# Moving the branch-merge accumulator from SBUF to DRAM, with the last branch's up-projections placed in the closing phase

A Trainium2 kernel in Tile, reviewed for correctness before it was run.

## The reference

~~~python
import math
import jax, jax.numpy as jnp
from jax import lax
import numpy as np
D_MODEL = 1024
BATCH = 1
SEQ = 512
DEPTH = 1
N_MEM = 256
N_BRANCH = 5
E_BRANCH = D_MODEL // 2
E_A = E_BRANCH
E_B = E_BRANCH
E_C = E_BRANCH
E_D = E_BRANCH
E_M = E_BRANCH
CONF_WIDTH = 31
H_B = 8
DH_B = E_B // H_B
SB_BLOCK = 128
H_C = 4
DH_C = E_C // H_C
MLSTM_CHUNK = 64
SHORT_CONV = 4
NB_D = 8
BW_D = E_D // NB_D
LRU_C = 8.0
H_M = 4
DH_M = E_M // H_M
EPS = 1e-6
SECTION_SIZES = (E_A, E_A, E_A,
                 E_B, E_B, E_B, E_B,
                 E_C, E_C, E_C, H_C, H_C, E_C, E_C,
                 E_D, E_D,
                 E_M, E_M,
                 N_BRANCH * D_MODEL)
N_IN = sum(SECTION_SIZES)
kernel_name = 'hybrid_gated_parallel_mixers'
def rmsnorm(x, g):
    xf = x.astype(jnp.float32)
    y = xf * lax.rsqrt(jnp.mean(xf * xf, axis=-1, keepdims=True) + EPS)
    return (y * g.astype(jnp.float32)).astype(x.dtype)
def layernorm(x, g, b):
    xf = x.astype(jnp.float32)
    mu = jnp.mean(xf, axis=-1, keepdims=True)
    var = jnp.mean(jnp.square(xf - mu), axis=-1, keepdims=True)
    y = (xf - mu) * lax.rsqrt(var + EPS)
    return (y * g.astype(jnp.float32) + b.astype(jnp.float32)).astype(x.dtype)
def causal_dwconv(x, w, b):
    k = w.shape[0]
    c = x.shape[-1]
    y = lax.conv_general_dilated(x, w.astype(x.dtype)[:, None, :], window_strides=(1,),
                                 padding=((k - 1, 0),),
                                 dimension_numbers=('NWC', 'WIO', 'NWC'),
                                 feature_group_count=c)
    return y + b.astype(x.dtype)
def stick_breaking_attention(q, k, v):
    b, s, h, d = q.shape
    scale = d ** -0.5
    qf, kf, vf = (t.astype(jnp.float32).transpose(0, 2, 1, 3) for t in (q, k, v))
    outs = []
    for blk in range(s // SB_BLOCK):
        q0 = blk * SB_BLOCK
        tk = q0 + SB_BLOCK
        z = jnp.einsum('bhqd,bhkd->bhqk', qf[:, :, q0:tk], kf[:, :, :tk]) * scale
        t_pos = q0 + jnp.arange(SB_BLOCK)[:, None]
        s_pos = jnp.arange(tk)[None, :]
        strict = s_pos < t_pos
        log_keep = jnp.where(strict, jax.nn.log_sigmoid(-z), 0.0)
        later = lax.cumsum(log_keep, axis=3, reverse=True) - log_keep
        w = jnp.where(strict, jnp.exp(jax.nn.log_sigmoid(z) + later), 0.0)
        outs.append(jnp.einsum('bhqk,bhkd->bhqd', w, vf[:, :, :tk]))
    o = jnp.concatenate(outs, axis=2)
    return o.transpose(0, 2, 1, 3).astype(q.dtype)
def mlstm_chunkwise(q, k, v, i_pre, log_f):
    b, s, h, d = q.shape
    L = MLSTM_CHUNK
    nc = s // L
    def chunks(t):
        t = t.astype(jnp.float32).reshape(b, nc, L, h, *t.shape[3:])
        return jnp.moveaxis(t, (1, 3), (0, 2))
    qc, kc, vc = chunks(q), chunks(k) * (d ** -0.5), chunks(v)
    ic, fc = chunks(i_pre), chunks(log_f)
    causal = jnp.tril(jnp.ones((L, L), dtype=bool))
    def step(carry, inp):
        c_mat, n_vec, m_prev = carry
        qb, kb, vb, ib, fb = inp
        bcum = jnp.cumsum(fb, axis=-1)
        d_log = jnp.where(causal, bcum[..., :, None] - bcum[..., None, :] + ib[..., None, :], -jnp.inf)
        inter = bcum + m_prev[..., None]
        m_t = jnp.maximum(inter, jnp.max(d_log, axis=-1))
        w_intra = jnp.exp(d_log - m_t[..., None])
        w_inter = jnp.exp(inter - m_t)
        scores = jnp.einsum('bhtd,bhsd->bhts', qb, kb) * w_intra
        num = (jnp.einsum('bhts,bhsd->bhtd', scores, vb)
               + w_inter[..., None] * jnp.einsum('bhvk,bhtk->bhtv', c_mat, qb))
        den = jnp.sum(scores, axis=-1) + w_inter * jnp.einsum('bhk,bhtk->bht', n_vec, qb)
        h_t = num / jnp.maximum(jnp.abs(den), jnp.exp(-m_t))[..., None]
        b_last = bcum[..., -1]
        w_log = b_last[..., None] - bcum + ib
        m_new = jnp.maximum(b_last + m_prev, jnp.max(w_log, axis=-1))
        w_state = jnp.exp(w_log - m_new[..., None])
        decay = jnp.exp(b_last + m_prev - m_new)
        c_new = decay[..., None, None] * c_mat + jnp.einsum('bhs,bhsv,bhsk->bhvk', w_state, vb, kb)
        n_new = decay[..., None] * n_vec + jnp.einsum('bhs,bhsk->bhk', w_state, kb)
        return (c_new, n_new, m_new), h_t
    init = (jnp.zeros((b, h, d, d), jnp.float32), jnp.zeros((b, h, d), jnp.float32),
            jnp.zeros((b, h), jnp.float32))
    _, hs = lax.scan(step, init, (qc, kc, vc, ic, fc))
    return jnp.moveaxis(hs, (0, 2), (1, 3)).reshape(b, s, h, d)
def rg_lru(x, w_a, b_a, w_x, b_x, lam):
    b, s, e = x.shape
    xf = x.astype(jnp.float32)
    xb = xf.reshape(b, s, NB_D, BW_D)
    r = jax.nn.sigmoid(jnp.einsum('bsnc,ncd->bsnd', xb, w_a.astype(jnp.float32)).reshape(b, s, e) + b_a)
    i = jax.nn.sigmoid(jnp.einsum('bsnc,ncd->bsnd', xb, w_x.astype(jnp.float32)).reshape(b, s, e) + b_x)
    log_a = LRU_C * r * jax.nn.log_sigmoid(lam.astype(jnp.float32))
    a = jnp.exp(log_a)
    u = jnp.sqrt(-jnp.expm1(2.0 * log_a)) * (i * xf)
    def combine(c1, c2):
        return (c1[0] * c2[0], c2[0] * c1[1] + c2[1])
    _, hs = lax.associative_scan(combine, (a, u), axis=1)
    return hs.astype(x.dtype)
def memory_attention(q, mem_n, w_mkv):
    b, s, _ = q.shape
    kv = mem_n @ w_mkv
    mk, mv = jnp.split(kv, 2, axis=-1)
    qh = q.reshape(b, s, H_M, DH_M).astype(jnp.float32)
    kh = mk.reshape(b, -1, H_M, DH_M).astype(jnp.float32)
    vh = mv.reshape(b, -1, H_M, DH_M).astype(jnp.float32)
    p = jax.nn.softmax(jnp.einsum('bshd,bmhd->bhsm', qh, kh) * (DH_M ** -0.5), axis=-1)
    o = jnp.einsum('bhsm,bmhd->bshd', p, vh)
    return o.reshape(b, s, E_M).astype(q.dtype)
def hybrid_layer(x, mem, norm_g, w_in, b_in, a_conv_w, a_conv_b, a_ln_g, a_ln_b,
                 c_conv_w, c_conv_b, c_f_bias, c_hn_g, d_conv_w, d_conv_b,
                 d_wa, d_ba, d_wx, d_bx, d_lambda, mem_norm_g, w_mkv, w_up, w_out):
    b, s, _ = x.shape
    h = rmsnorm(x, norm_g)
    proj = h @ w_in + b_in
    split_points = [int(v) for v in np.cumsum(SECTION_SIZES)[:-1]]
    (a_val, a_glu, a_z,
     b_q, b_k, b_v, b_z,
     c_q, c_k, c_v, c_i, c_f, c_o, c_z,
     d_x, d_z,
     m_q, m_z,
     gate_logits) = jnp.split(proj, split_points, axis=-1)
    u = a_val * jax.nn.sigmoid(a_glu)
    u = layernorm(causal_dwconv(u, a_conv_w, a_conv_b), a_ln_g, a_ln_b)
    y_a = jax.nn.silu(u) * jax.nn.silu(a_z)
    y_b = stick_breaking_attention(b_q.reshape(b, s, H_B, DH_B), b_k.reshape(b, s, H_B, DH_B),
                                   b_v.reshape(b, s, H_B, DH_B)).reshape(b, s, E_B)
    y_b = y_b * jax.nn.silu(b_z)
    qk = jax.nn.silu(causal_dwconv(jnp.concatenate([c_q, c_k], axis=-1), c_conv_w, c_conv_b))
    cq, ck = jnp.split(qk, 2, axis=-1)
    log_f = jax.nn.log_sigmoid((c_f + c_f_bias).astype(jnp.float32))
    hc = mlstm_chunkwise(cq.reshape(b, s, H_C, DH_C), ck.reshape(b, s, H_C, DH_C),
                         c_v.reshape(b, s, H_C, DH_C), c_i, log_f)
    mu = jnp.mean(hc, axis=-1, keepdims=True)
    var = jnp.mean(jnp.square(hc - mu), axis=-1, keepdims=True)
    hc = ((hc - mu) * lax.rsqrt(var + EPS)).reshape(b, s, E_C) * c_hn_g.astype(jnp.float32)
    y_c = hc.astype(x.dtype) * jax.nn.sigmoid(c_o) * jax.nn.silu(c_z)
    y_d = rg_lru(causal_dwconv(d_x, d_conv_w, d_conv_b), d_wa, d_ba, d_wx, d_bx, d_lambda)
    y_d = y_d * jax.nn.silu(d_z)
    y_m = memory_attention(m_q, rmsnorm(mem, mem_norm_g), w_mkv) * jax.nn.silu(m_z)
    gates = jax.nn.sigmoid(gate_logits).reshape(b, s, N_BRANCH, D_MODEL)
    merged = jnp.zeros_like(x)
    for n, y in enumerate((y_a, y_b, y_c, y_d, y_m)):
        merged = merged + gates[:, :, n] * (y @ w_up[n])
    return x + merged @ w_out
def setup_inputs(seed: int = 0) -> dict:
    key = jax.random.key(seed)
    ks = jax.random.split(key, 32)
    f32 = jnp.float32
    def nrm(k, shape, scale):
        return jax.random.normal(k, shape, f32) * scale
    u = jax.random.uniform(ks[20], (DEPTH, E_D), f32, minval=0.9, maxval=0.999)
    p = u ** (1.0 / LRU_C)
    d_lambda = jnp.log(p) - jnp.log1p(-p)
    return {
        'x': nrm(ks[0], (BATCH, SEQ, D_MODEL), 1.0),
        'mem': nrm(ks[1], (BATCH, N_MEM, D_MODEL), 1.0),
        'norm_g': 1.0 + nrm(ks[2], (DEPTH, D_MODEL), 0.02),
        'w_in': nrm(ks[3], (DEPTH, D_MODEL, N_IN), D_MODEL ** -0.5),
        'b_in': nrm(ks[4], (DEPTH, N_IN), 0.02),
        'a_conv_w': nrm(ks[5], (DEPTH, CONF_WIDTH, E_A), CONF_WIDTH ** -0.5),
        'a_conv_b': nrm(ks[6], (DEPTH, E_A), 0.02),
        'a_ln_g': 1.0 + nrm(ks[7], (DEPTH, E_A), 0.02),
        'a_ln_b': nrm(ks[8], (DEPTH, E_A), 0.02),
        'c_conv_w': nrm(ks[9], (DEPTH, SHORT_CONV, 2 * E_C), SHORT_CONV ** -0.5),
        'c_conv_b': nrm(ks[10], (DEPTH, 2 * E_C), 0.02),
        'c_f_bias': jnp.linspace(3.0, 6.0, H_C, dtype=f32)[None, :] + nrm(ks[11], (DEPTH, H_C), 0.1),
        'c_hn_g': 1.0 + nrm(ks[12], (DEPTH, E_C), 0.02),
        'd_conv_w': nrm(ks[13], (DEPTH, SHORT_CONV, E_D), SHORT_CONV ** -0.5),
        'd_conv_b': nrm(ks[14], (DEPTH, E_D), 0.02),
        'd_wa': nrm(ks[15], (DEPTH, NB_D, BW_D, BW_D), BW_D ** -0.5),
        'd_ba': nrm(ks[16], (DEPTH, E_D), 0.02),
        'd_wx': nrm(ks[17], (DEPTH, NB_D, BW_D, BW_D), BW_D ** -0.5),
        'd_bx': nrm(ks[18], (DEPTH, E_D), 0.02),
        'd_lambda': d_lambda,
        'mem_norm_g': 1.0 + nrm(ks[21], (DEPTH, D_MODEL), 0.02),
        'w_mkv': nrm(ks[22], (DEPTH, D_MODEL, 2 * E_M), D_MODEL ** -0.5),
        'w_up': nrm(ks[23], (DEPTH, N_BRANCH, E_BRANCH, D_MODEL), E_BRANCH ** -0.5),
        'w_out': nrm(ks[24], (DEPTH, D_MODEL, D_MODEL), D_MODEL ** -0.5),
        'final_norm_g': 1.0 + nrm(ks[25], (D_MODEL,), 0.02),
    }
def reference(x, mem, norm_g, w_in, b_in, a_conv_w, a_conv_b, a_ln_g, a_ln_b,
              c_conv_w, c_conv_b, c_f_bias, c_hn_g, d_conv_w, d_conv_b,
              d_wa, d_ba, d_wx, d_bx, d_lambda, mem_norm_g, w_mkv, w_up, w_out,
              final_norm_g):
    for l in range(DEPTH):
        x = hybrid_layer(x, mem, norm_g[l], w_in[l], b_in[l], a_conv_w[l], a_conv_b[l],
                         a_ln_g[l], a_ln_b[l], c_conv_w[l], c_conv_b[l], c_f_bias[l], c_hn_g[l],
                         d_conv_w[l], d_conv_b[l], d_wa[l], d_ba[l], d_wx[l], d_bx[l], d_lambda[l],
                         mem_norm_g[l], w_mkv[l], w_up[l], w_out[l])
    return rmsnorm(x, final_norm_g)
_first_inputs = setup_inputs
def setup_inputs(seed=0):
    import zlib
    import numpy as np
    out = dict(_first_inputs(seed))
    spreads = {}
    factors = {'norm_g': 4.581,
     'a_conv_b': 7.554,
     'a_ln_g': 8.0,
     'a_ln_b': 8.0,
     'c_conv_b': 8.0,
     'c_hn_g': 8.0,
     'd_ba': 8.0,
     'd_bx': 8.0,
     'mem_norm_g': 8.0,
     'final_norm_g': 2.802}
    for name, (base, spread) in spreads.items():
        noise = np.random.default_rng([zlib.crc32(name.encode()), seed]).standard_normal(out[name].shape)
        drawn = base * np.exp(spread * noise) if base else spread * noise
        out[name] = __import__('jax').numpy.asarray(drawn.astype(out[name].dtype))
    for name, factor in factors.items():
        out[name] = (out[name] * factor).astype(out[name].dtype)
    return out
_narrow_inputs = setup_inputs
def setup_inputs(seed=0):
    out = dict(_narrow_inputs(seed))
    wider = {'a_ln_g': 6.92,
     'a_ln_b': 7.27,
     'c_conv_b': 12.0,
     'c_hn_g': 7.72,
     'd_conv_b': 10.22,
     'd_ba': 9.68,
     'd_bx': 8.88,
     'final_norm_g': 3.17}
    for name, times in wider.items():
        mean = out[name].mean()
        out[name] = (mean + times * (out[name] - mean)).astype(out[name].dtype)
    return out
_drawn_inputs = setup_inputs
def setup_inputs(seed=0):
    import zlib
    import numpy as np
    out = dict(_drawn_inputs(seed))
    spreads = {}
    factors = {}
    for name, (base, spread) in spreads.items():
        noise = np.random.default_rng([zlib.crc32(name.encode()), seed]).standard_normal(out[name].shape)
        drawn = base * np.exp(spread * noise) if base else spread * noise
        out[name] = __import__('jax').numpy.asarray(drawn.astype(out[name].dtype))
    for name, factor in factors.items():
        out[name] = (out[name] * factor).astype(out[name].dtype)
    return out
~~~

## The kernel before

This version passed the check below.

Parts that the change does not touch are left out, as marked.

~~~python
from contextlib import ExitStack
import numpy as np
import concourse.bass as bass
import concourse.tile as tile
from concourse import mybir
from concourse.masks import make_identity
F32 = mybir.dt.float32
F32R = mybir.dt.float32r
AF = mybir.ActivationFunctionType
ALU = mybir.AluOpType
AX = mybir.AxisListType
PSUM = bass.MemoryType.PSUM
P = 128
S = 512
D = 1024
NK = D // P
NMEM = 256
E = 512
NE = E // P
EPS = 1e-6
NT = S // P
A_VAL, A_GLU, A_Z = 0, 512, 1024
B_Q, B_K, B_V, B_Z = 1536, 2048, 2560, 3072
C_Q, C_K, C_V, C_I, C_O, C_Z = 3584, 4096, 4608, 5120, 5128, 5640
D_X, D_Z = 6152, 6664
M_Q, M_Z = 7176, 7688
GATES = 8200
CM = [s + P * i for s in (A_VAL, A_GLU, A_Z, B_Q, B_K, B_Z, C_Q, C_K, C_O, C_Z, D_X, D_Z, M_Q, M_Z)
      for i in range(NE)] + [GATES + P * i for i in range(5 * NK)]
CM_INDEX = {c: i for i, c in enumerate(CM)}
_off = {}
_n = 0
for _name, _w in (("b_in", len(CM)), ("norm_g", NK), ("mem_g", NK), ("a_w", NE * 31), ("a_b", NE),
                  ("a_lg", NE), ("a_lb", NE), ("c_w", 8 * 4), ("c_b", 8), ("c_hn", NE),
                  ("d_w", NE * 4), ("d_b", NE), ("d_ba", NE), ("d_bx", NE), ("lam", NE)):
    _off[_name] = _n
    _n += _w
NCOLS = _n
NROW = 1024 + 8 + 4
TRI = {0: (0, 0, 512), 1: (1, 0, 384), 3: (1, 384, 128), 2: (2, 0, 256)}
BANKW = (512, 512, 256)
PAIRS = [(i, j) for j in range(NT) for i in range(j, NT)]
PIDX = {ij: n for n, ij in enumerate(PAIRS)}
PREP = 201
EVAC = 1
WST = 2
WHL = 6
NF = 10
NOP = 14
NY = 6
NWO = 11
WARM = 10
NKP = 1
NG = 6
STEPS = """
ac0 mp0 ac1 ma0 mp3 mp1 mp2 ma3 ma1 ac2 G4 G0 G4 ma2 G4 ac3 az0 U4 G4 G4 bp0 U4 G4 U4 U4 U4
G4 U4 az3 an0 G4 G0 ao0 bv0 az2 az1 bp1 G0 ao2 ao3 ao1 ba2 U4 cv1 ba1 G0 U0 U4 ba0 U0 bv1 U0
G0 cg0 U0 bp2 ba3 G0 bp3 G1 ba6 ba4 ba5 U0 ba7 U0 G0 G0 U0 U0 G1 G1 cp0 G1 G1 cv0 cp2 ch0
U1 U1 G1 cp1 ds0 U1 U1 G1 U1 ch1 U1 G2 ch2 G1 cn0 G2 U1 cp3 G2 U1 ch3 G2 cn1 dt1 U2 dt0
U2 U2 dn0 G2 G3 G2 U2 U2 dt2 G2 U2 dt3 G3 G2 U2 G3 dn1 U2 G3 G3 G3 G3 U3 U3 U3 U3
U3 G3 U3 U3 U3
"""
ENDS = """
"""
def build(ctx, tc, x, mem, memT, cols_d, rows_d, wcm, wbv, wcv0, wcv1, wmk, wmv, wup, wout, dw, fg, out):
    nc = tc.nc
    mm = nc.tensor.matmul
    act = nc.scalar.activation
    V = nc.vector
    G = nc.gpsimd
    const = ctx.enter_context(tc.tile_pool(name="const", bufs=1))
    wpool = ctx.enter_context(tc.tile_pool(name="wpool", bufs=3))
    pj = ctx.enter_context(tc.tile_pool(name="pj", bufs=3, space=PSUM))
    at = ctx.enter_context(tc.tile_pool(name="at", bufs=4, space=PSUM))
    po = ctx.enter_context(tc.tile_pool(name="po", bufs=1, space=PSUM))
    dram = ctx.enter_context(tc.tile_pool(name="dram", bufs=1, space=bass.MemoryType.DRAM))
    tpool = ctx.enter_context(tc.tile_pool(name="tpool", bufs=2))
    const.tile([P, 32], F32, name="pad0")
    ident = const.tile([P, P], F32, name="ident")
    ones512 = const.tile([P, P], F32R, name="ones512")
    cmask = const.tile([P, P], F32, name="cmask")
    merged = const.tile([P, NK, S], F32, name="merged")
    cols = const.tile([P, NCOLS], F32, name="cols")
    nc.sync.dma_start(out=cols, in_=cols_d)
    rows = const.tile([P, NROW], F32, name="rows")
    def col(name, i):
        o = _off[name] + i
        return cols[:, o:o + 1]
    make_identity(nc, ident)
    mean = const.tile([P, 1], F32, name="mean")
    V.memset(mean, 1.0 / D)
    with tc.tile_pool(name="setup", bufs=1) as sp:
        t2 = sp.tile([P, P], F32, name="t_b")
        V.memset(t2, 1.0 / 512)
        V.tensor_copy(ones512, t2)
        t4 = sp.tile([P, P], F32, name="t_d")
        V.memset(t4, 0.0)
        G.affine_select(out=cmask, in_=t4, pattern=[[1, P]], compare_op=ALU.is_ge, fill=-1e30, base=0,
                        channel_multiplier=-1)
    bq8 = const.tile([P, NE], F32, name="bq8")
    o = _off["b_in"] + CM_INDEX[B_Q]
    V.tensor_scalar_mul(bq8, cols[:, o:o + NE], 0.125)
    hpool = ctx.enter_context(tc.tile_pool(name="hpool", bufs=1, side="right"))
    hH = hpool.tile([P, NK, S], F32R, name="hH")
    hL = hpool.tile([P, NK, S], F32R, name="hL")
    hpool.tile([P, 64 - 8], F32, name="pad1")
    def rsqrt(v, pool):
        n = v.shape[1]
        s = pool.tile([P, n], F32, tag=f"rsq_s{n}", name="rsq_s", bufs=2)
        t = pool.tile([P, n], F32, tag=f"rsq_t{n}", name="rsq_t", bufs=2)
# ... lines 111 to 118 left out
    def load_w(src, n, scale=None, stage=wpool):
        st = stage.tile([P, 1056], F32, tag="wst", name="wst", bufs=WST)
        nc.sync.dma_start(out=st[:, :n], in_=src)
        res = []
        m = n // 2
        for half in range(2):
            hi = wpool.tile([P, 576], F32R, tag="whi", name="whi", bufs=WHL)
            lo = wpool.tile([P, 576], F32R, tag="wlo", name="wlo", bufs=WHL)
            f = st[:, half * m:(half + 1) * m]
            with tc.high_priority(offset=PREP):
                if scale is None:
                    act(hi[:, :m], f, AF.Copy)
                    V.tensor_tensor(out=lo[:, :m], in0=f, in1=f32(hi[:, :m]), op=ALU.subtract)
                else:
                    act(hi[:, :m], f, AF.Copy, scale=scale)
                    V.scalar_tensor_tensor(out=lo[:, :m], in0=f, scalar=scale, in1=f32(hi[:, :m]),
                                           op0=ALU.mult, op1=ALU.subtract)
            res.append((hi, lo))
        return res
    def load_w_add(src, n):
        st = wpool.tile([P, 1056], F32, tag="wst", name="wst", bufs=WST)
        nc.sync.dma_start(out=st[:, :n], in_=src)
        res = []
        m = n // 2
        for half in range(2):
            hi = wpool.tile([P, 576], F32R, tag="whi", name="whi", bufs=WHL)
            lo = wpool.tile([P, 576], F32R, tag="wlo", name="wlo", bufs=WHL)
            sl = slice(half * m, (half + 1) * m)
            with tc.high_priority(offset=PREP):
                act(lo[:, :m], st[:, sl], AF.Copy, scale=-1.0)
                G.dma_start(out=lo[:, :m], in_=src[:, sl], accum_op=ALU.add)
                act(hi[:, :m], st[:, sl], AF.Copy)
            res.append((hi, lo))
        return res
    def piece(w, k, n, per, o=0, c=None):
        hi, lo = w[k // per]
        sl = slice((k % per) * n + o, (k % per) * n + (o + c if c else n))
        return hi[:, sl], lo[:, sl]
    def mm3(ps, terms, first=True, last=True, check=False):
        n = len(terms)
        for i, (ah, al, bh, bl) in enumerate(terms):
            mm(ps, lhsT=ah, rhs=bh, start=first and i == 0, stop=False, skip_group_check=check)
            mm(ps, lhsT=ah, rhs=bl, start=False, stop=False, skip_group_check=check)
            mm(ps, lhsT=al, rhs=bh, start=False, stop=last and i == n - 1, skip_group_check=check)
    def proj(c, scale=None):
        w = load_w_add(wcm[CM_INDEX[c]], D) if c >= GATES else load_w(wcm[CM_INDEX[c]], D, scale)
        ps = pj.tile([P, S], F32, tag="pj", name="pj")
        mm3(ps, [(*piece(w, k, P, 4), hH[:, k, :], hL[:, k, :]) for k in range(NK)])
        return ps, col("b_in", CM_INDEX[c])
    def split_evac(ps, bias, hi, lo, scale=1.0):
        with tc.high_priority(offset=EVAC):
            act(hi, ps, AF.Identity, bias=bias)
            V.scalar_tensor_tensor(out=lo, in0=ps, scalar=bias, in1=f32(hi), op0=ALU.add, op1=ALU.subtract)
    def split_sb(f, hi, lo):
        act(hi, f, AF.Copy)
        V.tensor_tensor(out=lo, in0=f, in1=f32(hi), op=ALU.subtract)
    def silu_evac(ps, bias, dst):
        sg = tpool.tile([P, S], F32, tag="sg", name="sg")
        with tc.high_priority(offset=EVAC):
            act(sg, ps, AF.Sigmoid, bias=bias)
            V.scalar_tensor_tensor(out=dst, in0=ps, scalar=bias, in1=sg, op0=ALU.add, op1=ALU.mult)
    ypool = ctx.enter_context(tc.tile_pool(name="ypool", bufs=NY))
    mid = ExitStack()
    vpool = mid.enter_context(tc.tile_pool(name="vpool", bufs=2))
    def vtile():
        return vpool.tile([P, 33 * 64], F32R, tag="v", name="v")
    def vpair():
        v = vtile()
        return v[:, :1024], v[:, 1024:2048]
    warm = po.tile([P, S], F32, tag="po", name="warm")
    for _ in range(WARM):
        mm(warm[:, :P], lhsT=ident, rhs=ident, start=True, stop=True)
    start = ExitStack()
    spool = start.enter_context(tc.tile_pool(name="spool", bufs=1))
    memH = spool.tile([P, NK, NMEM], F32R, name="memH")
    memL = spool.tile([P, NK, NMEM], F32R, name="memL")
    mt = spool.tile([P, NK, NMEM], F32, name="mt")
    wkf = [spool.tile([P, D], F32, name=f"wkf{h}") for h in range(2)]
    def load_row(src, i, name):
        t = spool.tile([P, D], F32, tag=f"{name}{i}", name=f"{name}{i}")
        nc.sync.dma_start(out=t, in_=src[i * P:(i + 1) * P, :])
        return t
    def square_sum(t, ss):
        act(merged[:, :2, :].rearrange("p a b -> p (a b)"), t, AF.Square, accum_out=ss)
    def mean_rsqrt(ss):
        V.tensor_scalar(ss, ss, 1.0 / D, EPS, op0=ALU.mult, op1=ALU.add)
        return rsqrt(ss, spool)
    for i in range(2):
        sl = slice(i * 512, i * 512 + 512)
        nc.scalar.dma_start(out=wkf[0][:, sl], in_=wmk[0][:, sl])
    nc.scalar.preload_act_table_set("sqrt_and_others")
    for c in ((0, 2), (2, 4), (4, 8)):
        nc.sync.dma_start(out=mt[:, c[0]:c[1], :], in_=memT[:, c[0]:c[1], :])
    nc.sync.dma_start(out=wkf[1], in_=wmk[1])
    for k in range(NK):
        if k < 4:
            V.tensor_scalar_mul(mt[:, k, :], mt[:, k, :], col("mem_g", k))
        else:
            act(mt[:, k, :], mt[:, k, :], AF.Copy, scale=col("mem_g", k))
    kps = [at.tile([P, S], F32, tag="at", name="mk") for _ in range(2)]
    vps = [at.tile([P, S], F32, tag="at", name="mv") for _ in range(2)]
    def keys(h, w=None):
        ps = kps[h // 2][:, (h % 2) * NMEM:(h % 2 + 1) * NMEM]
        for k in range(NK):
            go, end = h % 2 == 0 and k == 0, k == NK - 1
            if w is None:
                mm(ps, lhsT=wkf[h][:, k * P:(k + 1) * P], rhs=mt[:, k, :], start=go, stop=end, skip_group_check=True)
            else:
                mm3(ps, [(*piece(w, k, P, 4), memH[:, k, :], memL[:, k, :])], first=go, last=end, check=True)
    keys(0)
    keys(1)
# ... lines 230 to 236 left out
    rx = spool.tile([P, NT], F32, name="rx")
    xt = [load_row(x, i, "xt") for i in range(2)]
    wv = [load_w(wmv[0], D)]
    xt += [load_row(x, i, "xt") for i in range(2, NT)]
    wv.append(load_w(wmv[1], D))
    rc = spool.tile([P, 2], F32, name="rc")
    mr = [load_row(mem, i, "mr") for i in range(2)]
    def values(u, w):
        for kk in range(2):
            k = 2 * u + kk
            wh, wl = piece(w, kk, 512, 1)
            for m in range(2):
                sl = slice(m * P, (m + 1) * P)
                mm(vps[m], lhsT=memH[:, k, sl], rhs=wh, start=k == 0, stop=False)
                mm(vps[m], lhsT=memH[:, k, sl], rhs=wl, start=False, stop=False)
                mm(vps[m], lhsT=memL[:, k, sl], rhs=wh, start=False, stop=k == NK - 1)
    def x_T(k):
        tp = pj.tile([P, S], F32, tag="pj", name="tp")
        for i in range(NT):
            nc.tensor.transpose(tp[:, i * P:(i + 1) * P], xt[i][:, k * P:(k + 1) * P], ident)
        act(hH[:, k, :], tp, AF.Copy, scale=col("norm_g", k))
        V.scalar_tensor_tensor(out=hL[:, k, :], in0=tp, scalar=col("norm_g", k), in1=f32(hH[:, k, :]),
                               op0=ALU.mult, op1=ALU.subtract)
    values(0, wv[0])
# ... lines 261 to 268 left out
    values(2, load_w(wmv[2], D))
    for k in range(4, NK):
        x_T(k)
    values(3, load_w(wmv[3], D))
    nc.sync.dma_start(out=rows, in_=rows_d.broadcast_to([P, NROW]))
    (mkH, mkL), (mvH, mvL) = vpair(), vpair()
    for m in range(2):
        square_sum(mr[m], rc[:, m:m + 1])
    rc = mean_rsqrt(rc)
    rps = po.tile([P, S], F32, tag="po", name="rps")
    for m in range(2):
        nc.tensor.transpose(rps[:, m * P:(m + 1) * P], rc[:, m:m + 1].broadcast_to([P, P]), ident)
    rm = spool.tile([P, NMEM], F32, name="rm")
    act(rm, rps[:, :NMEM], AF.Copy)
    for c in range(2):
        f = spool.tile([P, S], F32, tag="mkf", name="mkf", bufs=2)
        for h in range(2):
            sl = slice(h * NMEM, (h + 1) * NMEM)
            V.tensor_tensor(out=f[:, sl], in0=kps[c][:, sl], in1=rm, op=ALU.mult)
        split_sb(f, mkH[:, c * S:(c + 1) * S], mkL[:, c * S:(c + 1) * S])
    for m in range(2):
        hi, lo = mvH[:, m * 512:(m + 1) * 512], mvL[:, m * 512:(m + 1) * 512]
# ... lines 291 to 293 left out
    opool = mid.enter_context(tc.tile_pool(name="opool", bufs=NOP))
    fpool = mid.enter_context(tc.tile_pool(name="fpool", bufs=NF))
    zpool = mid.enter_context(tc.tile_pool(name="zpool", bufs=2))
    apool = mid.enter_context(tc.tile_pool(name="apool", bufs=2))
    kpool = mid.enter_context(tc.tile_pool(name="kpool", bufs=1))
    cpool = mid.enter_context(tc.tile_pool(name="cpool", bufs=1))
    def ytiles():
        return ypool.tile([P, S], F32R, tag="yH", name="yH"), ypool.tile([P, S], F32R, tag="yL", name="yL")
    def y_split(f):
        yh, yl = ytiles()
        split_sb(f, yh, yl)
        return yh, yl
    def op():
        return opool.tile([P, S], F32R, tag="op", name="op")
    def op_pair():
        return op(), op()
    def ft():
        return fpool.tile([P, S], F32, tag="f", name="f")
    def zt():
        return zpool.tile([P, S], F32, tag="z", name="z")
# ... lines 314 to 318 left out
    def split_proj(c, scale=None, bias=None):
        ps, b = proj(c, scale)
        hi, lo = op_pair()
        split_evac(ps, b if bias is None else bias, hi, lo)
        return hi, lo
    acc = [None] * NE
    def a_conv(i):
        ps, b = proj(A_GLU + i * P)
        sg = tpool.tile([P, S], F32, tag="sg", name="sg")
        with tc.high_priority(offset=EVAC):
            act(sg, ps, AF.Sigmoid, bias=b)
        ps, b = proj(A_VAL + i * P)
        u = apool.tile([P, 30 + S], F32, tag="u", name="u")
        V.memset(u[:, :30], 0.0)
        with tc.high_priority(offset=EVAC):
            V.scalar_tensor_tensor(out=u[:, 30:], in0=ps, scalar=b, in1=sg, op0=ALU.add, op1=ALU.mult)
        a = apool.tile([P, S], F32, tag=f"acc{i}", name=f"acc{i}", bufs=1)
        V.tensor_scalar(a, u[:, 0:S], col("a_w", i * 31), col("a_b", i), op0=ALU.mult, op1=ALU.add)
# ... lines 337 to 340 left out
    def log_exp_tables(after):
        with tc.issue_after(after.ins):
            return nc.scalar.preload_act_table_set("natural_log_exp_and_others")
    def chan_mean(tiles, name):
# ... lines 345 to 348 left out
        hi, lo = op_pair()
        split_sb(t, hi, lo)
        ps = at.tile([P, S], F32, tag="at", name=name)
        mm(ps, lhsT=ones512, rhs=hi, start=True, stop=False)
        mm(ps, lhsT=ones512, rhs=lo, start=False, stop=True)
        return ps
    def a_norm():
        mean = chan_mean(acc, "mean")
        sqs = []
        for i in range(NE):
            V.tensor_tensor(out=acc[i], in0=acc[i], in1=mean, op=ALU.subtract)
            sq = ft()
            act(sq, acc[i], AF.Square)
            sqs.append(sq)
        var = chan_mean(sqs, "var")
        rstd = ft()
        pre = log_exp_tables(act(rstd, var, AF.Copy, bias=EPS))
        with tc.issue_after(pre.ins):
            act(rstd, rstd, AF.Ln)
        act(rstd, rstd, AF.Exp, scale=-0.5)
        return rstd
    def a_out(i, rstd, z):
        a = acc[i]
        V.tensor_tensor(out=a, in0=a, in1=rstd, op=ALU.mult)
        sg = ft()
        act(sg, a, AF.Sigmoid, scale=col("a_lg", i), bias=col("a_lb", i))
        V.tensor_scalar(a, a, col("a_lg", i), col("a_lb", i), op0=ALU.mult, op1=ALU.add)
        V.tensor_tensor(out=sg, in0=sg, in1=z, op=ALU.mult)
        V.tensor_tensor(out=a, in0=a, in1=sg, op=ALU.mult)
        return y_split(a)
    SC = P ** -0.5
    def m_proj(h):
        return h, split_proj(M_Q + h * P), silu_proj(M_Z + h * P)
    def m_head(mp):
        h, (qh, ql), z = mp
        kh, kl = mkH[:, h * NMEM:(h + 1) * NMEM], mkL[:, h * NMEM:(h + 1) * NMEM]
        mx = cpool.tile([P, 4], F32, tag="mx", name="mx", bufs=4)
        sm = cpool.tile([P, 4], F32, tag="sm", name="sm", bufs=4)
# ... lines 387 to 389 left out
        for tp in range(2):
            sc = at.tile([P, S], F32, tag="at", name="msc")
# ... lines 392 to 400 left out
            for ti in range(2):
                t = 2 * tp + ti
                act(pr(t), sc[:, ti * NMEM:(ti + 1) * NMEM], AF.Exp, scale=SC,
                    bias=mx[:, t:t + 1], accum_out=sm[:, t:t + 1])
        V.reciprocal(sm, sm)
        for t in range(NT):
            V.tensor_scalar_mul(pr(t), pr(t), sm[:, t:t + 1])
        o = po.tile([P, S], F32, tag="po", name="po")
        for m in range(2):
            tp = at.tile([P, S], F32, tag="at", name="tp")
# ... lines 411 to 415 left out
            vs = slice(m * 512 + h * P, m * 512 + (h + 1) * P)
            mm3(o, [(mvH[:, vs], mvL[:, vs], ph, pl)], first=m == 0, last=m == 1)
        V.tensor_tensor(out=z, in0=o, in1=z, op=ALU.mult)
        return y_split(z)
    def v_half(src, n):
        if n <= 256:
            banks = [pj.tile([P, S], F32, tag="pj", name="pj") for _ in range(2)]
            dst = [banks[t // 2][:, (t % 2) * 256:(t % 2) * 256 + n] for t in range(NT)]
        else:
            banks = [pool.tile([P, S], F32, tag=tag, name=tag) for pool, tag in ((pj, "pj"), (at, "at"), (pj, "pj"), (at, "at"))]
            dst = [b[:, :n] for b in banks]
        for u in range(2):
            w = load_w(src[u], 4 * n)
            for kk in range(4):
                k = 4 * u + kk
                wh, wl = piece(w, kk, n, 2)
                for t in range(NT):
                    tsl = slice(t * P, (t + 1) * P)
                    first = k == 0 and (n > 256 or t % 2 == 0)
                    mm(dst[t], lhsT=hH[:, k, tsl], rhs=wh, start=first, stop=False, skip_group_check=True)
                    mm(dst[t], lhsT=hH[:, k, tsl], rhs=wl, start=False, stop=False, skip_group_check=True)
                    mm(dst[t], lhsT=hL[:, k, tsl], rhs=wh, start=False, stop=k == NK - 1, skip_group_check=True)
        return enumerate(dst)
    bv = {}
    kps = []
    def b_setup():
        for i in range(NKP):
            ks = []
            for b in range(3):
                k = kpool.tile([P, S + 2], F32, name=f"kp{i}{b}")
                ks.append(k)
                for c in ((S,), (384, 513), (256,))[b]:
                    G.memset(k[:, c:c + 1], 1.0)
            kps.append(ks)
    def b_v(half):
        v5 = vtile()[:, :2048].rearrange("p (t a b c) -> p t a b c", t=NT, a=2, b=4)
        for t, d in v_half(wbv[half], 256):
            with tc.high_priority(offset=EVAC):
                f = ft()[:, :256]
                V.tensor_tensor(out=f, in0=d, in1=rows[:, half * 256:half * 256 + 256], op=ALU.add)
# ... lines 456 to 460 left out
    HALF = (slice(0, 64), slice(64, 128))
    def b_pair_proj(p):
        q, k, kl = op_pair(), op_pair(), op_pair()
        ps, _ = proj(B_Q + p * P, 0.125)
        b = bq8[:, p:p + 1]
        with tc.high_priority(offset=EVAC):
            for h, r in enumerate(HALF):
                act(q[h][r], ps[r], AF.Identity, bias=b[r])
# ... lines 469 to 480 left out
    def b_head(pp, hh):
# ... lines 482 to 487 left out
        for b, ts in enumerate(((3,), (2, 0), (1,))):
            z_ps = at.tile([P, S], F32, tag="at", name="zb")
# ... lines 490 to 516 left out
        for b in range(3):
            n = BANKW[b]
            w_ps = at.tile([P, S], F32, tag="at", name="wb")
# ... lines 520 to 531 left out
        o = po.tile([P, S], F32, tag="po", name="po")
# ... lines 533 to 544 left out
    def c_v(half):
        v4 = vtile()[:, :8 * 258].rearrange("p (t h c) -> p t h c", t=NT, h=2)
        if half == 1:
            cst["if"] = cpool.tile([P, NT, 8], F32, name="ifT")
# ... lines 549 to 562 left out
    onesf = const.tile([P, 16], F32, name="onesf")
    const.tile([P, 8], F32, name="pad2")
# ... lines 565 to 567 left out
    def c_gates():
        ift = cst["if"]
        ips = at.tile([P, S], F32, tag="at", name="ips")
        fps = at.tile([P, S], F32, tag="at", name="fps")
# ... lines 572 to 576 left out
        pre = log_exp_tables(act(lf, fps[:4], AF.Abs))
        with tc.issue_after(pre.ins):
            act(lf, lf, AF.Exp, scale=-1.0)
        act(lf, lf, AF.Ln, bias=1.0)
# ... lines 581 to 591 left out
        crow = dram.tile([4, S], F32, name="crow")
        nc.sync.dma_start(out=crow, in_=cc)
        O = cpool.tile([4, 16], F32, name="Osum")
        A2 = [ft()[:4] for _ in range(3)]
        def a2(n):
            return A2[n // 4][:, (n % 4) * P:(n % 4 + 1) * P]
        for j in range(NT):
            for i in range(j, NT):
# ... lines 600 to 606 left out
                if i == j + 1:
                    V.tensor_copy(oc, tot)
                else:
                    V.tensor_tensor(out=oc, in0=O[:, 4 * j + i - 1:4 * j + i], in1=tot, op=ALU.add)
                V.tensor_scalar_add(dst, src, oc)
        tps = at.tile([P, S], F32, tag="at", name="tps")
# ... lines 613 to 616 left out
        acol = cpool.tile([P, 40], F32, name="acol")
        V.tensor_copy(acol, tps[:, :40])
        em = cpool.tile([P, 16], F32, name="em")
        with tc.issue_after(pre.ins):
            last = act(em, tps[:, 40:56], AF.Exp, scale=-1.0)
        cst.update(crow=crow, acol=acol, em=em)
        d_rates(last)
    def c_conv(c, i):
        ps, b = proj(c)
        u = apool.tile([P, 3 + S], F32, tag="u", name="u")
        V.memset(u[:, :3], 0.0)
        with tc.high_priority(offset=EVAC):
            act(u[:, 3:], ps, AF.Identity, bias=b)
        return conv4(u, "c_w", "c_b", i)
# ... lines 631 to 636 left out
    def c_qk(c, i):
        a = c_conv(c, i)
        hi, lo = op_pair()
        sg = ft()
        act(sg, a, AF.Sigmoid)
        V.tensor_tensor(out=a, in0=a, in1=sg, op=ALU.mult)
        split_sb(a, hi, lo)
        return hi, lo
    def c_proj(h):
# ... lines 646 to 649 left out
        sg = tpool.tile([P, S], F32, tag="sg", name="sg")
        with tc.high_priority(offset=EVAC):
            act(sg, ps, AF.Sigmoid, bias=b)
        V.tensor_tensor(out=z, in0=z, in1=sg, op=ALU.mult)
        return h, q, k, z
    def c_head(cp):
# ... lines 656 to 662 left out
        cb = ft()
        nc.sync.dma_start(out=cb, in_=cst["crow"][h:h + 1, :].broadcast_to([P, S]))
        ws = [ft() for _ in range(3)]
        def wsub(j, i):
# ... lines 667 to 676 left out
        zb = [at.tile([P, S], F32, tag="at", name="zb") for _ in range(3)]
# ... lines 678 to 685 left out
        for b in range(3):
# ... lines 687 to 691 left out
            V.tensor_tensor(out=lo[:, :n], in0=f, in1=f32(hi[:, :n]), op=ALU.subtract)
            pp.append((hi, lo))
        hn = ft()
        st = cpool.tile([P, NT, 6], F32, tag="st", name="st", bufs=2)
        mv = cpool.tile([P, NT, 2], F32, tag="mv", name="mv", bufs=2)
        rr = cpool.tile([P, NT], F32, tag="rr", name="rr", bufs=2)
        if ("kk", h // 2) not in cst:
            cst["kk", h // 2] = cpool.tile([P, 2 * NT], F32, tag="kk", name="kk", bufs=2)
        kk = cst["kk", h // 2][:, hs * NT:(hs + 1) * NT]
        em3 = em.rearrange("p (t h) -> p t h", t=NT)
        for i in range(NT):
            og = at.tile([P, S], F32, tag="at", name="og")
# ... lines 704 to 723 left out
    def c_norm(heads):
# ... lines 725 to 728 left out
        for n, (h, hn, z) in enumerate(heads):
            h3 = hn.rearrange("p (t c) -> p t c", t=NT)
            V.tensor_tensor(out=h3, in0=h3, in1=kk[:, n * NT:(n + 1) * NT].rearrange("p (t c) -> p t c", c=1).broadcast_to([P, NT, P]), op=ALU.mult)
            tp = po.tile([P, S], F32, tag="po", name="po")
            for i in range(NT):
                nc.tensor.transpose(tp[:, i * P:(i + 1) * P], hn[:, i * P:(i + 1) * P], ident)
            V.scalar_tensor_tensor(out=z, in0=tp, scalar=col("c_hn", h), in1=z, op0=ALU.mult, op1=ALU.mult)
            res.append(y_split(z))
        return res
    def d_rates(after):
        lam = cols[:, _off["lam"]:_off["lam"] + NE]
        t = cpool.tile([P, NE], F32, name="lt")
        q = cpool.tile([P, NE], F32, name="lq")
        zz = cpool.tile([P, NE], F32, name="lz")
        sc = cpool.tile([P, NE], F32, name="lsc")
        with tc.issue_after(after.ins):
            act(t, lam, AF.Abs)
            act(t, t, AF.Exp, scale=-1.0)
# ... lines 747 to 759 left out
    def d_setup():
        vh, vl = vpair()
        for b in range(2):
            stg = ft()
            for r in HALF:
                nc.sync.dma_start(out=stg[r], in_=dw[b])
            hi, lo = vh[:, b * 512:(b + 1) * 512], vl[:, b * 512:(b + 1) * 512]
            split_sb(stg, hi, lo)
            dst_[b] = (hi, lo)
    def d_tile(i):
        ps, b = proj(D_X + i * P)
        u = apool.tile([P, 3 + S], F32, tag="u", name="u")
        V.memset(u[:, :3], 0.0)
        with tc.high_priority(offset=EVAC):
            act(u[:, 3:], ps, AF.Identity, bias=b)
        z = silu_proj(D_Z + i * P)
# ... lines 776 to 778 left out
        for b, h in enumerate(HALF):
# ... lines 780 to 784 left out
            ps = at.tile([P, S], F32, tag="at", name="dps")
# ... lines 786 to 794 left out
    def d_scan(tiles):
        for i, r, ig, th, z in tiles:
            act(r, r, AF.Exp, scale=dst_["sc"][:, i:i + 1])
        sq = []
        for i, r, ig, th, z in tiles:
            t = ft()
            act(t, r, AF.Square)
            V.scalar_tensor_tensor(out=th, in0=t, scalar=1.0, in1=th, op0=ALU.add, op1=ALU.mult)
            sq.append(t)
        for i, r, ig, th, z in tiles:
            act(th, th, AF.Sqrt, scale=-1.0)
        res = []
        for (i, r, ig, th, z), t in zip(tiles, sq):
            V.tensor_tensor(out=ig, in0=ig, in1=th, op=ALU.mult)
            V.tensor_tensor_scan(t, r, ig, 0.0, op0=ALU.mult, op1=ALU.add)
            V.tensor_tensor(out=t, in0=t, in1=z, op=ALU.mult)
            res.append(y_split(t))
        return res
    upw = {}
    gates = {n: [] for n in range(5)}
    ups = dict.fromkeys(range(5), 0)
    begun = set()
    def gate(n):
        d = len(gates[n])
        ps, b = proj(GATES + n * D + d * P)
        g = tpool.tile([P, S], F32, tag="g", name="g", bufs=NG)
        with tc.high_priority(offset=EVAC):
            act(g, ps, AF.Sigmoid, bias=b)
        gates[n].append(g)
    def up(n, ys):
        d = ups[n]
        ups[n] += 1
        if d % 2 == 0:
            upw[n] = load_w(wup[n, d // 2], 1024)
        g = gates[n][d]
        ps = pj.tile([P, S], F32, tag="pj", name="pj")
        mm3(ps, [(*piece(upw[n], 4 * (d % 2) + k, P, 4), *ys[k]) for k in range(NE)])
        first = d not in begun
        begun.add(d)
        with tc.high_priority(offset=EVAC):
            V.tensor_tensor(out=merged[:, d, :] if first else g, in0=g, in1=ps, op=ALU.mult)
        if not first:
            V.tensor_tensor(out=merged[:, d, :], in0=merged[:, d, :], in1=g, op=ALU.add)
    st = {}
    ys = {n: [None] * 4 for n in range(5)}
    def step(s):
        c, i = s[:-1], int(s[-1])
        if c == "mp":
            st[s] = m_proj(i)
        elif c == "ma":
            ys[4][i] = m_head(st[f"mp{i}"])
        elif c == "ac":
            a_conv(i)
        elif c == "an":
            st["rstd"] = a_norm()
        elif c == "az":
            st[s] = silu_proj(A_Z + i * P)
        elif c == "ao":
            ys[0][i] = a_out(i, st["rstd"], st[f"az{i}"])
        elif c == "bv":
            b_v(i)
        elif c == "bp":
            st[s] = b_pair_proj(i)
        elif c == "ba":
            p = st[f"bp{i // 2}"]
            b_head(p, i % 2)
            if s[:-1] + str(i ^ 1) in st:
                ys[1][i // 2] = y_split(p[4])
            st[s] = True
        elif c == "cv":
            c_v(i)
        elif c == "cg":
            c_gates()
        elif c == "cp":
            st[s] = c_proj(i)
        elif c == "ch":
            st[s] = c_head(st[f"cp{i}"])
        elif c == "cn":
            ys[2][2 * i:2 * i + 2] = c_norm([st[f"ch{2 * i}"], st[f"ch{2 * i + 1}"]])
        elif c == "ds":
            d_setup()
        elif c == "dt":
            st[s] = d_tile(i)
        elif c == "dn":
            ys[3][2 * i:2 * i + 2] = d_scan([st[f"dt{2 * i}"], st[f"dt{2 * i + 1}"]])
        elif c == "G":
            gate(i)
        elif c == "U":
            assert None not in ys[i]
            up(i, ys[i])
        else:
            raise ValueError(s)
    b_setup()
# ... lines 888 to 890 left out
    epool = ctx.enter_context(tc.tile_pool(name="epool", bufs=1))
    mH = epool.tile([P, NK, S], F32R, name="mH")
    mL = epool.tile([P, NK, S], F32R, name="mL")
    nc.sync.dma_start(out=rows[:, :D], in_=fg.broadcast_to([P, D]))
    def load_out(half, k2):
        st = wpool.tile([P, 1056], F32, tag="wst", name="wst", bufs=WST)
        nc.sync.dma_start(out=st[:, :D], in_=wout[half, k2])
        res = []
        for kk in range(2):
            hi = epool.tile([P, S], F32R, tag="woH", name="woH", bufs=NWO)
            lo = epool.tile([P, S], F32R, tag="woL", name="woL", bufs=NWO)
            f = st[:, kk * S:(kk + 1) * S]
            with tc.high_priority(offset=PREP):
                act(hi, f, AF.Copy)
                V.tensor_tensor(out=lo, in0=f, in1=f32(hi), op=ALU.subtract)
            res.append((hi, lo))
        return res
    last = ENDS.split()
    wo = []
    for d in range(NK):
        while min(ups.values()) <= d:
            step(last.pop(0))
        if d % 2 == 0:
            wo += load_out(0, d // 2)
        split_sb(merged[:, d, :], mH[:, d, :], mL[:, d, :])
    xr, sums, quarter = [], {}, {}
    def parts_of(t):
        return 2 if t == NT - 1 else 1
    for t in range(NT):
        xr.append(merged[:, 2 * t:2 * t + 2, :].rearrange("p a b -> p (a b)"))
        nc.sync.dma_start(out=xr[t], in_=x[t * P:(t + 1) * P, :])
    for half in range(2):
        if half:
            wo = [hl for k2 in range(4) for hl in load_out(1, k2)]
        for t in range(NT):
            tsl = slice(t * P, (t + 1) * P)
            parts = parts_of(t) if half else 1
            w = S // parts
            for c in range(parts):
                cs = slice(half * S + c * w, half * S + (c + 1) * w)
                ps = pj.tile([P, S], F32, tag="pj", name="pj")
                mm3(ps[:, :w], [(mH[:, k, tsl], mL[:, k, tsl], wo[k][0][:, c * w:(c + 1) * w], wo[k][1][:, c * w:(c + 1) * w])
                                for k in range(NK)])
                xo = xr[t][:, cs]
                V.tensor_tensor(out=xo, in0=xo, in1=ps[:, :w], op=ALU.add)
                ss = epool.tile([P, 1], F32, name=f"ss{t}_{half}_{c}")
                junk = at.tile([P, S], F32, tag="at", name="junk")
                act(junk[:, :w], xo, AF.Square, scale=D ** -0.5, accum_out=ss)
                last = half == 1 and c == parts - 1
                if last:
                    root = epool.tile([P, 1], F32, name=f"root{t}")
                    act(root, ss, AF.Sqrt, scale=0.25, bias=quarter[t])
                v = epool.tile([P, 1], F32, name=f"v{t}_{half}_{c}")
                if last:
                    V.tensor_scalar(v, ss, sums[t], 0.25, op0=ALU.add, op1=ALU.mult)
                else:
                    V.tensor_scalar_add(v, ss, sums[t] if half or c else EPS)
                sums[t] = v
                if not last and half == (parts_of(t) > 1):
                    quarter[t] = epool.tile([P, 1], F32, name=f"quarter{t}")
# ... lines 951 to 954 left out
            rs = epool.tile([P, 1], F32, name=f"rs{t}")
            V.reciprocal(rs, root)
            V.scalar_tensor_tensor(out=rs, in0=rs, scalar=sums[t], in1=root, op0=ALU.mult, op1=ALU.add)
            V.reciprocal(rs, rs)
            lo_, hi_ = xr[t][:, :512], xr[t][:, 512:]
            V.tensor_scalar_mul(lo_, lo_, rs)
            nc.sync.dma_start(out=out[t * P:(t + 1) * P, :512], in_=lo_)
            act(hi_, hi_, AF.Copy, scale=rs)
            nc.scalar.dma_start(out=out[t * P:(t + 1) * P, 512:], in_=hi_)
def _layout(a):
# ... lines 965 to 968 left out
    w_in, b_in = a["w_in"][0], a["b_in"][0]
    w3 = w_in.reshape(NK, P, -1)
    wcm = np.empty((len(CM), P, NK, P), w_in.dtype)
    for i, s in enumerate(CM):
        wcm[i] = w3[:, :, s:s + P].transpose(1, 0, 2)
# ... lines 974 to 983 left out
    rows = np.concatenate([b_in[B_V:B_V + 512], b_in[C_V:C_V + 520], a["c_f_bias"][0]])[None]
    wm = a["w_mkv"][0].reshape(NK, P, 2 * E)
    wmk = wm[:, :, :E].reshape(NK, P, 4, P).transpose(2, 1, 0, 3).reshape(4, P, NK * P)
    wmv = wm[:, :, E:].reshape(4, 2, P, E).transpose(0, 2, 1, 3).reshape(4, P, 2 * E)
    wup = a["w_up"][0].reshape(5, NE, P, 4, 2, P).transpose(0, 3, 2, 4, 1, 5).reshape(5, 4, P, 1024)
# ... lines 989 to 992 left out
    return [c(v) for v in (
        a["x"][0], a["mem"][0], a["mem"][0].T.reshape(NK, P, NMEM).transpose(1, 0, 2), cols, rows, wcm.reshape(len(CM), P, D),
        np.stack([tok(B_V, 256), tok(B_V + 256, 256)]), tok(C_V, 256), tok(C_V + 256, 264),
        wmk, wmv, wup, a["w_out"][0].reshape(4, 2, P, 2, S).transpose(3, 0, 2, 1, 4).reshape(2, 4, P, 2 * S), dw, a["final_norm_g"][None])]
def kernel(**inputs):
# ... lines 998 to 1002 left out
    for i, v in enumerate(arrays):
        ins[f"in_{i}"] = v
        args.append(nc.dram_tensor(f"in_{i}", v.shape, mybir.dt.from_np(v.dtype), kind="ExternalInput").ap())
    args.append(nc.dram_tensor("out_0", (S, D), F32, kind="ExternalOutput").ap())
    with tile.TileContext(nc, schedule_with_timeline_sim=True) as tc:
        with ExitStack() as ctx:
            build(ctx, tc, *args)
    r = run_bass_kernel_spmd(nc, [ins], core_ids=[0])
    return r.results[0]["out_0"].reshape(1, S, D)
~~~

## The change

The change frees the 16 KiB per partition held by `merged` for the whole kernel. Each gated branch product now goes into one of eight DRAM tiles `msum{d}`, the first by a plain DMA and the next three by accumulating DMAs. Branch 3 runs last: it loads the partial sum back into a temporary, adds its own product and splits the sum straight into `mH` and `mL`, which is why its `U3` steps move to `ENDS`. The residual rows get tiles of their own in `epool`, and the discarded output of the square sums goes to `hL` instead of `merged`.

~~~diff
--- before.py
+++ after.py
@@ -56,12 +56,12 @@
 ac0 mp0 ac1 ma0 mp3 mp1 mp2 ma3 ma1 ac2 G4 G0 G4 ma2 G4 ac3 az0 U4 G4 G4 bp0 U4 G4 U4 U4 U4
 G4 U4 az3 an0 G4 G0 ao0 bv0 az2 az1 bp1 G0 ao2 ao3 ao1 ba2 U4 cv1 ba1 G0 U0 U4 ba0 U0 bv1 U0
 G0 cg0 U0 bp2 ba3 G0 bp3 G1 ba6 ba4 ba5 U0 ba7 U0 G0 G0 U0 U0 G1 G1 cp0 G1 G1 cv0 cp2 ch0
 U1 U1 G1 cp1 ds0 U1 U1 G1 U1 ch1 U1 G2 ch2 G1 cn0 G2 U1 cp3 G2 U1 ch3 G2 cn1 dt1 U2 dt0
-U2 U2 dn0 G2 G3 G2 U2 U2 dt2 G2 U2 dt3 G3 G2 U2 G3 dn1 U2 G3 G3 G3 G3 U3 U3 U3 U3
-U3 G3 U3 U3 U3
+U2 U2 dn0 G2 G3 G2 U2 U2 dt2 G2 U2 dt3 G3 G2 U2 G3 dn1 U2 G3 G3 G3 G3
 """
 ENDS = """
+U3 U3 U3 U3 U3 G3 U3 U3 U3
 """
 def build(ctx, tc, x, mem, memT, cols_d, rows_d, wcm, wbv, wcv0, wcv1, wmk, wmv, wup, wout, dw, fg, out):
     nc = tc.nc
     mm = nc.tensor.matmul
@@ -78,9 +78,8 @@
     const.tile([P, 32], F32, name="pad0")
     ident = const.tile([P, P], F32, name="ident")
     ones512 = const.tile([P, P], F32R, name="ones512")
     cmask = const.tile([P, P], F32, name="cmask")
-    merged = const.tile([P, NK, S], F32, name="merged")
     cols = const.tile([P, NCOLS], F32, name="cols")
     nc.sync.dma_start(out=cols, in_=cols_d)
     rows = const.tile([P, NROW], F32, name="rows")
     def col(name, i):
@@ -198,9 +197,9 @@
         t = spool.tile([P, D], F32, tag=f"{name}{i}", name=f"{name}{i}")
         nc.sync.dma_start(out=t, in_=src[i * P:(i + 1) * P, :])
         return t
     def square_sum(t, ss):
-        act(merged[:, :2, :].rearrange("p a b -> p (a b)"), t, AF.Square, accum_out=ss)
+        act(hL[:, :2, :].rearrange("p a b -> p (a b)"), t, AF.Square, accum_out=ss)
     def mean_rsqrt(ss):
         V.tensor_scalar(ss, ss, 1.0 / D, EPS, op0=ALU.mult, op1=ALU.add)
         return rsqrt(ss, spool)
     for i in range(2):
@@ -813,8 +812,10 @@
     upw = {}
     gates = {n: [] for n in range(5)}
     ups = dict.fromkeys(range(5), 0)
     begun = set()
+    LAST = 3
+    msum = [dram.tile([P, S], F32, name=f"msum{d}") for d in range(NK)]
     def gate(n):
         d = len(gates[n])
         ps, b = proj(GATES + n * D + d * P)
         g = tpool.tile([P, S], F32, tag="g", name="g", bufs=NG)
@@ -828,14 +829,22 @@
             upw[n] = load_w(wup[n, d // 2], 1024)
         g = gates[n][d]
         ps = pj.tile([P, S], F32, tag="pj", name="pj")
         mm3(ps, [(*piece(upw[n], 4 * (d % 2) + k, P, 4), *ys[k]) for k in range(NE)])
-        first = d not in begun
-        begun.add(d)
+        if n == LAST:
+            m = tpool.tile([P, S], F32, tag="sg", name="m")
+            with tc.high_priority(offset=PREP):
+                nc.sync.dma_start(out=m, in_=msum[d])
         with tc.high_priority(offset=EVAC):
-            V.tensor_tensor(out=merged[:, d, :] if first else g, in0=g, in1=ps, op=ALU.mult)
-        if not first:
-            V.tensor_tensor(out=merged[:, d, :], in0=merged[:, d, :], in1=g, op=ALU.add)
+            V.tensor_tensor(out=g, in0=g, in1=ps, op=ALU.mult)
+        if n == LAST:
+            V.tensor_tensor(out=m, in0=m, in1=g, op=ALU.add)
+            split_sb(m, mH[:, d, :], mL[:, d, :])
+        elif d not in begun:
+            begun.add(d)
+            nc.sync.dma_start(out=msum[d], in_=g)
+        else:
+            G.dma_start(out=msum[d], in_=g, accum_op=ALU.add)
     st = {}
     ys = {n: [None] * 4 for n in range(5)}
     def step(s):
         c, i = s[:-1], int(s[-1])
@@ -911,14 +920,13 @@
         while min(ups.values()) <= d:
             step(last.pop(0))
         if d % 2 == 0:
             wo += load_out(0, d // 2)
-        split_sb(merged[:, d, :], mH[:, d, :], mL[:, d, :])
     xr, sums, quarter = [], {}, {}
     def parts_of(t):
         return 2 if t == NT - 1 else 1
     for t in range(NT):
-        xr.append(merged[:, 2 * t:2 * t + 2, :].rearrange("p a b -> p (a b)"))
+        xr.append(epool.tile([P, D], F32, name=f"xr{t}"))
         nc.sync.dma_start(out=xr[t], in_=x[t * P:(t + 1) * P, :])
     for half in range(2):
         if half:
             wo = [hl for k2 in range(4) for hl in load_out(1, k2)]
~~~

## The check

The check is the build for the chip, then a run in the instruction-level simulator with its race detector on. The run must end, and the outputs must be finite and agree with the reference within bounds. The ways it can end:

A. it passes
B. a data race: two accesses to the same memory (SBUF, PSUM or DRAM) that nothing orders, a PSUM bank conflict among them
C. a semaphore race: a wait that different increments can meet, or an increment or clear that is not ordered with a wait and can change what the wait sees
D. deadlock or hang: instructions wait on each other for ever, whether the build finds the cycle, the simulator stops, or the run times out
E. NaN or inf turns up in an output or on the way
F. wrong values: finite, but they differ from the reference by more than the check allows
G. a read of memory that was never written or still holds another tile's data, or an access out of bounds
H. the build refuses the kernel: no space, an operand or instruction that the hardware rules do not allow, or a check of the builder such as low-precision accumulation
I. the chip stops the program with an error

## The review, before the run

**1. The new scratch target in `square_sum` (least trust).** The throwaway squares used to go to `merged[:, :2, :]`, which held nothing until the first `up`. They now go to `hL[:, :2, :]`, a live operand of every projection. This is safe only if every call comes before `x_T(0)` and `x_T(1)`, which write `hL[:, 0, :]` and `hL[:, 1, :]`.

There are two groups of calls. The token calls must precede `x_T`, because their rsqrt normalises the rows, so those are harmless. The memory calls are visible: `for m in range(2): square_sum(mr[m], rc[:, m:m + 1])`. They stand after `for k in range(4, NK): x_T(k)` and after `values(3, ...)`.

`x_T(0..3)` is not shown. `xt` is created after the gap at 230–236. The gap at 291–293 is the body of the memory-value split, and step `ac0` needs all eight `hH` slices. The only place left is the gap at 261–268, ahead of `values(2, ...)`. The memory squares therefore land on finished `hL` slices 0 and 1, and nothing rewrites them.

Tile does not help here. It sees write after write, then reads, and keeps program order. There is no race and no unwritten memory; the last writer is simply the wrong one. `proj` then reads `hL[p,0,s] = mem[128+p,s]²` and `hL[p,1,s] = mem[128+p,512+s]²`.

Size of the error:
- `hL` should be a rounding residue, but 256 of the 1024 channels now hold squares with mean 1 and mean square 3.
- `mm3` multiplies them by the high half of `w_in`, whose scale is 1/32, so the error is about sqrt(256·3)/32 ≈ 0.87.
- The true projection has a spread of about 4.58, the factor on `norm_g`.
- That is about 19% in every `proj` and `v_half` result, finite, in all five branches and the gates.

**2. `msum` in DRAM.** Writers are `nc.sync.dma_start(out=msum[d], in_=g)` and `G.dma_start(out=msum[d], in_=g, accum_op=ALU.add)`; the reader is `nc.sync.dma_start(out=m, in_=msum[d])`. The Trainium skill's page "DMA: Bandwidth & Descriptors" says that DMAs on a queue are not ordered by the queue, and that an accumulate needs the earlier DMA's semaphore. These are pool tiles, so Tile emits those waits, as it does for `crow`. `begun` makes the first write a plain one. Branches 4, 0, 1 and 2 finish within `STEPS`, so each tile gets four contributions before its load. The accumulate is issued from GpSimd without a cast. Safe.

**3. `ENDS` counts.** `STEPS` keeps seven `G3`; `ENDS` holds eight `U3` and one `G3`. The loop `while min(ups.values()) <= d` pops one `U3` per `d`, and at `d` = 5 it pops `G3` and then `U3`. The list ends exactly at `d` = 7. `mH` and `mL` are bound before the first `U3`. Safe.

**4. Slots.** Seven `G3` against `NG = 6`: the seventh sigmoid waits for the first `U3`, in the same order as before. `m` shares tag `sg` with two slots, and each is released by `split_sb`. `g` is held until its DMA has read it. `ys[3]`, `upw`, `g` and `hH` live in pools that outlast `mid`. No cycle found.

**5. Space.** `const` loses 16 KiB per partition and `epool` gains four `xr` tiles of 4 KiB. The closing phase breaks even and the middle phase gains room.

**6. Build rules.** The Square output is now F32R while `accum_out` stays F32. A refusal is unlikely. The flattened view is 1024 wide, matching `mr[m]`.

**7. Closing phase.** `xr[t]` no longer aliases the accumulator, so the loads of `x` cannot overwrite sums. The add and split of `m` match the old arithmetic. PSUM use is unchanged.

Chances: A 4%, B 3%, C 1%, D 3%, E 1%, F 84%, G 2%, H 2%, I 0%.

Forecast: F

## The result

The version gave wrong values.

~~~text
output 0 (1, 512, 1024): relative error 5.784e-01 (under 2e-2 is asked for); farthest at (0, 48, 758): 5.521378993988037 for -5.114839553833008
~~~

## Why

**The lines.** The change removes `merged` from `const`, so `square_sum` needs another place for squares that nobody reads. It takes this one:

`act(hL[:, :2, :].rearrange("p a b -> p (a b)"), t, AF.Square, accum_out=ss)`

Only `accum_out=ss` is wanted. `merged[:, :2, :]` was dead until the first `up`, so any caller could scribble on it. `hL[:, 0, :]` and `hL[:, 1, :]` are dead until `x_T(0)` and `x_T(1)` write the low halves of the normalised input there.

**The order.**
1. `x_T` is defined after `xt` is loaded. `x_T(4)` to `x_T(7)` are printed just before `values(3, ...)`. The calls for 0 to 3 are not printed; the natural place is the omitted stretch between `values(0, ...)` and `values(2, ...)`.
2. After `values(3, ...)` come `for m in range(2):` and `square_sum(mr[m], rc[:, m:m + 1])`. They overwrite both slices, and the pass with `m` = 1 leaves its squares there.
3. No later printed line writes `hL`. `proj` reads `hL[:, k, :]` and `v_half` reads `hL[:, k, tsl]`.

Tile keeps this order, so the detector has no race to report and every byte read has been written. The sums in `rc` are right; the damage is in the side output.

**The arithmetic.** Slice 0 holds `mem[128+p, s]²` and slice 1 `mem[128+p, 512+s]²`, where a rounding residue belongs. `mm3`, and the matmuls of `v_half`, multiply them by the high weights, of scale 1/32. With a mean square of 3 over 256 channels, each projection is off by about sqrt(768)/32 ≈ 0.87, against a spread of about 4.58.

The 0.578 is larger than that 19%, and the attention branches can enlarge it:
- **Memory attention:** scores spread over about 4.58·8 ≈ 37 and are off by about 0.87·8 ≈ 7 in the exponent.
- **Stick-breaking:** scores have a spread of about 4.58² ≈ 21 and are off by about 4.58·0.87·√2 ≈ 5.6.

Errors of that size can change which key wins. This makes the reported figure plausible; it does not derive it.

**Repair.** None is shown. A small one moves the two memory `square_sum` calls ahead of the first `x_T` (not run). `mr` and `rc` already exist before `values(0, ...)`, and `x_T(0)` and `x_T(1)` would then overwrite the squares before any projection reads the slices. That would cure the fault, not hide it, because the scratch would once again be dead memory. Another target of that size, dead at every call of `square_sum`, could serve as well (not run either).

**Not involved, by reading.** The plain and accumulating DMAs into `msum`, the split into `mH` and `mL`, the move of `U3` to `ENDS` and the new `xr` tiles all compute the same sums as before.

**Not settled.** No run isolates the `square_sum` line, so a second error is not excluded by measurement. The place of `x_T(0)` to `x_T(3)` is inferred. The farthest element, (0, 48, 758), points at nothing in particular, since all tokens are affected.

## On a chip

Yes: the overwrite is properly ordered and simply wrong, so a chip would compute the same kind of bad projections and raise no error. This rests on the code alone; no chip run is shown.

## The review in hindsight

The forecast was right, and its cause fits the result. The deciding step was to ask of the new scratch target when it is dead, and then to place each caller of `square_sum` against `x_T`: the memory calls are printed after `for k in range(4, NK):`, and no printed line rewrites slices 0 and 1 afterwards. Noting that Tile preserves this order also ruled out the race and unwritten-memory letters.

One step was left unfinished. The review stopped at "about 19% in every `proj` and `v_half` result" and did not carry the error through the attention scores, whose spread can be worked out from the same input factors. The measured 57.8% at the output is well above that figure. The letter did not depend on it, since either number is far over the 2e-2 bound.

## What to carry to other kernels

When a buffer that served as a dump for unwanted output is removed, list every call that writes to the dump and check that the replacement is dead at each of them, not only at the first. A framework that orders accesses by program order will faithfully keep a wrong last writer, so neither the race detector nor the check for unwritten memory speaks up. A correct `accum_out` says nothing about what the instruction's main output destroyed.
